# A change to a kernel

A Trainium2 kernel in Tile. Each change is traced through the code before it is run; then its result is given, and at the end why.

## The inputs

From the reference program:

~~~python
D_MODEL = 1024
BATCH = 1
SEQ = 256
DEPTH = 1
DEC_BATCH = 1
DEC_SEQ = 256
PAST_LEN = 128
GRID_W = 64
NA_HEADS = 16
NA_HEAD_DIM = 64
NA_WIDTH = NA_HEADS * NA_HEAD_DIM
WIN_R = 8
WIN_C = 16
QCB = WIN_C
KCB = 2 * WIN_C
NCB = GRID_W // QCB
SSD_EXPAND = 2
D_INNER = SSD_EXPAND * D_MODEL
SSD_HEAD_DIM = 64
SSD_HEADS = D_INNER // SSD_HEAD_DIM
SSD_GROUPS = 8
SSD_STATE = 128
SSD_CONV = 5
SSD_CHUNK = 128
CONV_CH = D_INNER + 2 * SSD_GROUPS * SSD_STATE
MEM_TOKENS = 256
MEM_HEADS = 4
MEM_HEAD_DIM = 256
MEM_WIDTH = MEM_HEADS * MEM_HEAD_DIM
N_BRANCH = 3
D_FF = 2816
IN_SIZES = (NA_WIDTH, NA_WIDTH, NA_WIDTH, MEM_WIDTH, D_INNER, CONV_CH, 2 * SSD_HEADS, N_BRANCH * D_MODEL)
IN_WIDTH = 3 * NA_WIDTH + MEM_WIDTH + D_INNER + CONV_CH + 2 * SSD_HEADS + N_BRANCH * D_MODEL
RMS_EPS = 1e-6
NEG_INF = -1e30
kernel_name = 'hybrid_na_ssd_memory_encoder'
_first_inputs = setup_inputs
_narrow_inputs = setup_inputs
~~~

The reference program's inputs, by name, type and shape:

~~~text
x_prompt: float32 [1, 256, 1024]
x_sample: float32 [1, 256, 1024]
mem_prompt: float32 [1, 256, 1024]
mem_sample: float32 [1, 256, 1024]
ffn1_norm: float32 [1, 1024]
ffn1_w_gate: float32 [1, 1024, 2816]
ffn1_w_up: float32 [1, 1024, 2816]
ffn1_w_down: float32 [1, 2816, 1024]
mix_norm: float32 [1, 1024]
w_in: float32 [1, 1024, 13376]
na_q_norm: float32 [1, 64]
na_k_norm: float32 [1, 64]
na_rpb: float32 [1, 16, 15, 31]
conv_w: float32 [1, 5, 4096]
conv_b: float32 [1, 4096]
dt_bias_f: float32 [1, 32]
dt_bias_b: float32 [1, 32]
a_log_f: float32 [1, 32]
a_log_b: float32 [1, 32]
ssd_d: float32 [1, 32]
ssd_norm: float32 [1, 2048]
mem_norm: float32 [1, 1024]
w_mem_kv: float32 [1, 1024, 2048]
mem_q_norm: float32 [1, 256]
mem_k_norm: float32 [1, 256]
w_br_na: float32 [1, 1024, 1024]
w_br_ssd: float32 [1, 2048, 1024]
w_br_mem: float32 [1, 1024, 1024]
w_out: float32 [1, 1024, 1024]
ffn2_norm: float32 [1, 1024]
ffn2_w_gate: float32 [1, 1024, 2816]
ffn2_w_up: float32 [1, 1024, 2816]
ffn2_w_down: float32 [1, 2816, 1024]
~~~

## The kernel

This version passes the check below. Parts that the changes do not touch are left out, as marked.

~~~python
from collections import deque
import numpy as np
import concourse.bass as bass
from concourse import mybir
F32 = mybir.dt.float32
F32R = mybir.dt.float32r
I32 = mybir.dt.int32
AF = mybir.ActivationFunctionType
ALU = mybir.AluOpType
AX = mybir.AxisListType
PSUM = bass.MemoryType.PSUM
D = 1024
NT = 512
KD = 8
DFF = 2816
HALF = 11
EPS = 1e-6
MAGIC = float(0x5F3759DF)
NEG = -1e30
KEY0 = (0, 8, 24, 32)
STRIP0 = (16, 8, 8, 0)
COL_V, COL_QM, COL_Z, COL_X, COL_B, COL_C, COL_DT, COL_G = (
    2048, 3072, 4096, 6144, 8192, 9216, 10240, 10304)
def make_plan():
    s = []
    def a(kind, key, mat, col, ks=((0, 8),), m=128):
        s.append((kind, key, [(mat, k0, nk, col, m) for k0, nk in ks]))
    def quad(kind, q, mat, col):
        for c in range(4):
            s.append((kind, (q, c), [(mat, 2 * c, 2, col, 512)]))
# ... lines 31 to 38 left out
    def gate(br, j):
        a("gate", (br, j), "w_in", COL_G + 1024 * ("na", "ssd", "mem").index(br) + 128 * j)
    def branch(br, j):
        a("br", (br, j), "w_br_" + br, 128 * j, ks=((0, 8), (8, 8)) if br == "ssd" else ((0, 8),))
# ... lines 43 to 45 left out
    quad("vm", 0, "w_mem_kv", 1024)
    quad("vm", 1, "w_mem_kv", 1536)
    quad("qm", 0, "w_in", COL_QM)
    quad("qm", 1, "w_in", COL_QM + 512)
    quad("v", 0, "w_in", COL_V)
    quad("v", 1, "w_in", COL_V + 512)
    for hf in range(2):
        quad("q", hf, "w_in", 512 * hf)
        quad("k", hf, "w_in", 1024 + 512 * hf)
    for j in range(8):
# ... lines 56 to 68 stand in the diff
        gate("ssd", j)
    for j in range(8):
        branch("ssd", j)
    for m in range(8):
        a("wo", m, "w_out", m * 128)
    ffn("ffn2")
    return s
PLAN = make_plan()
CHUNKS = [c for _, _, cs in PLAN for c in cs]
OFFS = np.concatenate([[0], np.cumsum([128 * nk * m for _, _, nk, _, m in CHUNKS])])
WTOTAL = int(OFFS[-1])
PCOLS = {}
_n = 0
for _name, _w in (("ffn1", 8), ("mix", 8), ("mem", 8), ("ffn2", 8), ("cw", 160), ("cb", 32), ("qn", 1), ("kn", 1),
                  ("mqn", 2), ("mkn", 2), ("sn", 16), ("dd", 16), ("dtb", 1), ("al", 1)):
# ... lines 84 to 90 stand in the diff
        nc = self.nc
        self.T, self.V, self.S, self.G = nc.tensor, nc.vector, nc.scalar, nc.gpsimd
        pool = lambda name, bufs, **kw: ctx.enter_context(tc.tile_pool(name=name, bufs=bufs, **kw))
        self.pc = pool("pc", 1)
        self.pg = pool("pg", 67)
        self.pb = pool("pb", 6)
        self.pw = pool("pw", 3)
        self.ps_ = pool("psm", 12)
        self.pm = pool("pm", 5, space=PSUM)
        self.pd = pool("pd", 3, space=PSUM)
        self.dr = pool("dr", 1, space=bass.MemoryType.DRAM)
        self.uid = 0
# ... lines 103 to 109 stand in the diff
        self.uid += 1
        return f"{p}{self.uid}"
    def g(self, dt=F32, p="g", shape=(128, 512)):
        return self.pg.tile(list(shape), dt, tag="g", name=self.name(p))
    def big(self, p="b"):
        return self.pb.tile([128, 1024], F32, tag="b", name=self.name(p))
    def small(self, n, p="s"):
        return self.ps_.tile([128, n], F32, tag="s%d" % (8 if n <= 8 else 32), name=self.name(p))
    def bank(self, p="m"):
        return self.pm.tile([128, 512], F32, tag="m", name=self.name(p))
    def sbank(self, p="d"):
        return self.pd.tile([128, 512], F32, tag="d", name=self.name(p))
# ... lines 122 to 136 stand in the diff
        self.tt(lo, x, hi.bitcast(F32), ALU.subtract)
    def split_tile(self, x, p):
        hi, lo = self.g(F32R, p + "h"), self.g(F32R, p + "l")
        self.S.copy(hi, x)
        self.sub_hi(lo, x, hi)
        return hi, lo
    def split_gain(self, x, gain, p):
        hi, lo = self.g(F32R, p + "h"), self.g(F32R, p + "l")
        self.act(hi, x, AF.Copy, scale=gain)
        self.stt(lo, x, gain, hi.bitcast(F32), ALU.mult, ALU.subtract)
# ... lines 147 to 158 stand in the diff
            i = self.n_dma
            _, _, nk, _, m = CHUNKS[i]
            if m == 64 or m == 128 or m == 512:
                n = nk * m
            t = self.pw.tile([128, 1024], F32, tag="raw", name=self.name("wr"))
            src = self.a["w"][int(OFFS[i]):int(OFFS[i + 1])].rearrange("(p n) -> p n", p=128)
            self.nc.sync.dma_start(out=t[:, :n], in_=src)
            self.raw[i] = t
            self.n_dma += 1
            if self.n_dma - self.n_split > 2:
                break
        while self.n_split < min(ci + 3, len(CHUNKS)):
            i = self.n_split
            _, _, nk, _, m = CHUNKS[i]
            n = nk * m
            if i not in self.raw:
                self.ahead(ci)
                continue
            t = self.raw.pop(i)
            hi = self.pw.tile([128, 1024], F32R, tag="hi", name=self.name("wh"))
            lo = self.pw.tile([128, 1024], F32R, tag="lo", name=self.name("wl"))
            self.S.copy(hi[:, :n], t[:, :n])
            self.tt(lo[:, :n], t[:, :n], hi[:, :n].bitcast(F32), ALU.subtract)
            v = lambda z: z[:, :n].rearrange("p (k m) -> p k m", k=nk)
            self.split[i] = (v(hi), v(lo))
# ... lines 184 to 207 stand in the diff
            f()
    def run(self):
        self.setup()
        ci = 0
        for kind, key, chunks in PLAN:
            pre = getattr(self, "pre_" + kind, None)
            if pre:
                pre(key)
            evac = getattr(self, "do_" + kind)(key, list(range(ci, ci + len(chunks))))
            ci += len(chunks)
            if not self.hold:
# ... lines 219 to 225 stand in the diff
        self.consts = self.pc.tile([128, NCONST], F32, name="consts")
        self.params = self.pc.tile([128, NPAR], F32, name="params")
        S = self.S
        S.dma_start(out=self.params, in_=self.a["params"])
        self.x = []
        for k in range(KD):
            t = self.g(p="x")
            S.dma_start(out=t, in_=self.a["xT"][:, k, :])
# ... lines 234 to 243 stand in the diff
        self.scr_x = self.dr.tile([KD, 128, NT], F32, name="scr_x")
        self.scr_v = self.dr.tile([NT, D], F32, name="scr_v")
        self.scr_r = self.dr.tile([2, 32, 2, 256], F32, name="scr_r")
        self.scr_o = self.dr.tile([16, 128, NT], F32, name="scr_o")
        self.ahead(-1)
        self.xs_start("ffn1")
        for k in range(KD):
            self.x_tile(k)
        c0 = PCOLS["sn"]
        self.ts(self.half, self.params[:, c0:c0 + 32], 0.5, ALU.mult)
    def xs_start(self, which):
        self.xg, self.acc, self.gname = [], None, which
    def sq_tile(self, x):
        q = self.g(p="sq")
        self.act(q, x, AF.Square)
        if self.acc is None:
            self.acc = q
        else:
            self.tt(self.acc, self.acc, q, ALU.add)
    def x_tile(self, k):
        self.xg.append(self.split_gain(self.x[k], self.par(self.gname, k), "xg"))
        self.sq_tile(self.x[k])
# ... lines 266 to 282 stand in the diff
            self.T.matmul(ps[:, s], self.ones, dg[:, s], start=True, stop=True)
        return ps
    def t_R(self, acc):
        ps = self.rows_to_cols(acc)
        dg = self.spread(self.rsqrt(ps[:, 0:4], 4, 1.0 / D))
        yield
        ps = self.spread_mm(dg)
        self.R = self.g(p="R")
        self.V.tensor_copy(self.R, ps)
        self.hold = False
    def unit(self, cis, xs, m=128):
        ps = self.bank()
        n = sum(CHUNKS[c][2] for c in cis)
        i = 0
        for c in cis:
            self.ahead(c)
            wh, wl = self.split.pop(c)
            for kk in range(CHUNKS[c][2]):
                xh, xl = xs[i]
                self.T.matmul(ps[:m], wh[:, kk, :], xh, start=i == 0, stop=False)
                self.T.matmul(ps[:m], wh[:, kk, :], xl, start=False, stop=False)
                self.T.matmul(ps[:m], wl[:, kk, :], xh, start=False, stop=i == n - 1)
                i += 1
        return ps
    def quad(self, key, cis, xs):
        _, c = key
        if c == 0:
            self.qb = [self.bank("q") for _ in range(4)]
        ci, = cis
        self.ahead(ci)
        wh, wl = self.split.pop(ci)
        order = [(kk, t) for kk in range(2) for t in range(4)] if c < 3 else [(kk, t) for t in range(4) for kk in range(2)]
        for kk, t in order:
            k = 2 * c + kk
            xh, xl = (z[:, t * 128:(t + 1) * 128] for z in xs[k])
            self.T.matmul(self.qb[t], xh, wh[:, kk, :], start=k == 0, stop=False)
            self.T.matmul(self.qb[t], xl, wh[:, kk, :], start=False, stop=False)
            self.T.matmul(self.qb[t], xh, wl[:, kk, :], start=False, stop=k == KD - 1)
        return self.qb if c == 3 else None
    def do_g(self, key, cis):
# ... lines 323 to 325 left out
        ps = self.unit(cis, self.xg)
        def evac():
            t = self.g(p="gp")
            self.tt(t, ps, self.R, ALU.mult)
            s = self.g(p="sl")
            self.act(s, t, AF.Silu)
            self.tt(s, s, self.R, ALU.mult)
            self.sR = s
        return evac
    def do_u(self, key, cis):
        f, j = key
        ps = self.unit(cis, self.xg)
        def evac():
            t = self.g(p="h")
            self.tt(t, ps, self.sR, ALU.mult)
            self.h.append(self.split_tile(t, "h"))
        return evac
    def pre_d(self, key):
        f, hf, m = key
# ... lines 345 to 351 stand in the diff
        f, hf, m = key
        ps = self.unit(cis, self.h)
        def evac():
            x = self.x[m]
            self.stt(x, ps, 0.5, x, ALU.mult, ALU.add)
            if hf == 1:
                if f == "ffn1":
                    self.sq_tile(x)
                    if m == 7:
                        self.later("u", self.t_u(self.acc))
                else:
                    self.G.dma_start(out=self.a["out"][m], in_=x)
        return evac
    def t_mem(self):
# ... lines 366 to 372 stand in the diff
        for k in range(KD):
            self.mg.append(self.split_gain(raw[k], self.par("mem", k), "mg"))
            q = self.g(p="mq")
            self.act(q, raw[k], AF.Square)
            if acc is None:
                acc = q
            else:
                self.tt(acc, acc, q, ALU.add)
# ... lines 381 to 386 stand in the diff
        yield from self.t_R(acc)
        yield
        self.u = []
        for k in range(KD):
            t = self.g(p="ut")
            self.stt(t, self.x[k], self.par("mix", k), self.R, ALU.mult, ALU.mult)
            self.u.append(self.split_tile(t, "u"))
            self.G.dma_start(out=self.scr_x[k], in_=self.x[k])
            if k % 2:
                yield
# ... lines 397 to 399 left out
    def do_km(self, key, cis):
        qb = self.quad(key, cis, self.mg)
        if qb is None:
            return None
        q = key[0]
        def evac():
            raw = []
            for t in range(4):
                r = self.g(p="kr")
                self.act(r, qb[t], AF.Copy, scale=self.rm[:, t:t + 1])
                raw.append(r)
            self.later(("km", q), self.t_qkm(raw, "mkn", self.o.setdefault("km", {}), q))
        return evac
    def do_vm(self, key, cis):
        qb = self.quad(key, cis, self.mg)
        if qb is None:
            return None
        def evac():
            for t in range(4):
                r = self.g(p="vm")
                self.act(r, qb[t], AF.Copy, scale=self.rm[:, t:t + 1])
# ... lines 421 to 424 left out
    def do_qm(self, key, cis):
        qb = self.quad(key, cis, self.u)
        if qb is None:
            return None
        q = key[0]
        def evac():
            raw = []
            for t in range(4):
                r = self.g(p="qr")
                self.S.copy(r, qb[t])
                raw.append(r)
            self.later(("qm", q), self.t_qkm(raw, "mqn", self.o.setdefault("qm", {}), q))
            for h in (2 * q, 2 * q + 1):
                for b in range(2):
                    self.later(("am", h, b), self.t_am(h, b), (("qm", q), ("km", q)))
        return evac
    def t_qkm(self, raw, gain, dst, q):
        ss = self.small(8, "ss")
        for t in range(4):
            for h in range(2):
# ... lines 445 to 450 stand in the diff
                self.ts(v, v, r[:, 2 * t + h:2 * t + h + 1], ALU.mult)
        yield
        for ct in range(4):
            ps = self.sbank("tr")
            for t in range(4):
                s = slice(t * 128, (t + 1) * 128)
                self.T.transpose(ps[:, s], raw[t][:, ct * 128:(ct + 1) * 128], self.ident)
            o = self.g(p="qkT")
            self.ts(o, ps, self.par(gain, ct % 2), ALU.mult)
            dst[4 * q + ct] = o
            if ct % 2:
                yield
    def t_am(self, h, b):
        qT, kT = self.o["qm"], self.o["km"]
        bs = slice(b * 256, (b + 1) * 256)
        ps = self.sbank("am")
        for qt in range(2):
            for ct in range(2):
                self.T.matmul(ps[:, qt * 256:(qt + 1) * 256],
                              qT[2 * h + ct][:, b * 256 + qt * 128:b * 256 + (qt + 1) * 128],
                              kT[2 * h + ct][:, bs], start=ct == 0, stop=ct == 1)
        mx, nm, sm, rc = (self.small(2, "mx") for _ in range(4))
        self.V.tensor_reduce(out=mx, in_=ps.rearrange("p (q k) -> p q k", q=2), op=ALU.max, axis=AX.X)
        self.ts(nm, mx, -1.0 / 16, ALU.mult)
        p = self.g(p="pm")
        for qt in range(2):
            self.act(p[:, qt * 256:(qt + 1) * 256], ps[:, qt * 256:(qt + 1) * 256], AF.Exp,
                     scale=1.0 / 16, bias=nm[:, qt:qt + 1], accum_out=sm[:, qt:qt + 1])
        self.V.reciprocal(rc, sm)
        for qt in range(2):
            v = p[:, qt * 256:(qt + 1) * 256]
            self.ts(v, v, rc[:, qt:qt + 1], ALU.mult)
        yield
        ps = self.sbank("amT")
        for kt in range(2):
            for qt in range(2):
                self.T.transpose(ps[:, kt * 256 + qt * 128:kt * 256 + (qt + 1) * 128],
                                 p[:, qt * 256 + kt * 128:qt * 256 + (kt + 1) * 128], self.ident)
        pT = self.g(p="pmT")
        self.S.copy(pT, ps)
        yield
        ps = self.sbank("amo")
        for ct in range(2):
            c0 = (h % 2) * 256 + ct * 128
            for kt in range(2):
                self.T.matmul(ps[:, ct * 256:(ct + 1) * 256], self.o[("vm", h // 2, 2 * b + kt)][:, c0:c0 + 128],
                              pT[:, kt * 256:(kt + 1) * 256], start=kt == 0, stop=kt == 1)
        for ct in range(2):
            k = ("om", 2 * h + ct)
            if k not in self.o:
                self.o[k] = (self.g(F32R, "omh"), self.g(F32R, "oml"))
            hi, lo = self.o[k]
            v = ps[:, ct * 256:(ct + 1) * 256]
            self.S.copy(hi[:, bs], v)
            self.sub_hi(lo[:, bs], v, hi[:, bs])
    def do_v(self, key, cis):
        qb = self.quad(key, cis, self.u)
        if qb is None:
            return None
        q = key[0]
        def evac():
# ... lines 512 to 518 stand in the diff
        if qb is None:
            return None
        q = key[0]
        def evac():
            raw = []
            for t in range(4):
                r = self.g(p=which + "r")
                self.S.copy(r, qb[t])
                raw.append(r)
            self.o[(which, q)] = raw
            self.later((which, q), self.t_qkn(raw))
            if which == "k":
                for pr in range(4 * q, 4 * q + 4):
                    self.later(("na", pr), self.t_na(pr), (("q", q), ("k", q)))
        return evac
    def do_k(self, key, cis):
        return self.do_q(key, cis, "k")
    def t_qkn(self, raw):
        ss = self.small(32, "ns")
        for t in range(4):
            j = self.g(p="jn")
            self.act(j, raw[t], AF.Square)
# ... lines 541 to 546 stand in the diff
    def t_na(self, pr):
        V, S, T = self.V, self.S, self.T
        hf, lp = divmod(pr, 4)
        vt = self.big("nv").rearrange("p (b n c) -> p b n c", b=2, n=4)
        sv = self.scr_v
# ... lines 552 to 560 stand in the diff
        ps = self.sbank("qT")
        for t in range(4):
            T.transpose(ps[:, t * 128:(t + 1) * 128], self.o[("q", hf)][t][:, cs], self.ident)
        qv = qbd.rearrange("p (b n h r c) -> p b n h r c", b=2, n=4, h=2, r=4)
        pv = ps.rearrange("p (b r n c) -> p b n r c", b=2, r=4, n=4)
        for h in range(2):
            rows = slice(64 * h, 64 * h + 64)
            for b in range(2):
                for n in range(0, 4, 4):
                    self.ts(qv[rows, b, :, h, :, :], pv[rows, b], self.par("qn", 0, rows), ALU.mult)
        yield
        ps = self.sbank("kT")
        for t in range(4):
            T.transpose(ps[:, t * 128:(t + 1) * 128], self.o[("k", hf)][t][:, cs], self.ident)
        kT = self.g(p="kT")
        self.act(kT, ps, AF.Copy, scale=self.par("kn"))
        bias = self.g(p="bi")
        bv = bias.rearrange("p (n r k) -> p n r k", n=4, r=4)
        sv4 = st[:, :192].rearrange("p (r k) -> p r k", r=4)
        for n in range(4):
            self.tt(bv[:, n], sv4[:, :, STRIP0[n]:STRIP0[n] + 32],
                    self.namask[:, n:n + 1, :].to_broadcast([128, 4, 32]), ALU.add)
        yield
        hi, lo = self.g(F32R, "onh"), self.g(F32R, "onl")
        self.o[("on", pr)] = (hi, lo)
        q4 = qbd.rearrange("p (b n q) -> p b n q", b=2, n=4)
        for b in range(2):
            ps = self.sbank("ns")
            kv = kT[:, b * 256:(b + 1) * 256].rearrange("p (r k) -> p r k", r=4)
            for n in range(4):
                T.matmul(ps[:, n * 128:(n + 1) * 128].rearrange("p (r k) -> p r k", r=4), q4[:, b, n, :],
                         kv[:, :, KEY0[n]:KEY0[n] + 32], start=True, stop=True)
            t_ = self.g(p="nt")
            self.stt(t_, ps, 0.125, bias, ALU.mult, ALU.add)
            mx, sm, rc = (self.small(4, "nm") for _ in range(3))
            V.tensor_reduce(out=mx, in_=t_.rearrange("p (n k) -> p n k", n=4), op=ALU.max, axis=AX.X, negate=True)
            for n in range(4):
                v = t_[:, n * 128:(n + 1) * 128]
                self.act(v, v, AF.Exp, bias=mx[:, n:n + 1], accum_out=sm[:, n:n + 1])
            V.reciprocal(rc, sm)
            for n in range(4):
                v = t_[:, n * 128:(n + 1) * 128]
                self.ts(v, v, rc[:, n:n + 1], ALU.mult)
            yield
            ps = self.sbank("nT")
            for n in range(4):
                T.transpose(ps[:, n * 128:(n + 1) * 128], t_[:, n * 128:(n + 1) * 128], self.ident)
            pT = self.g(p="npT")
            S.copy(pT, ps)
            yield
            ps = self.sbank("no")
            for n in range(4):
                T.matmul(ps[:, n * 128:(n + 1) * 128], vt[:, b, n, :], pT[:, n * 128:(n + 1) * 128], start=True, stop=True)
            for h in range(2):
                rows = slice(64 * h, 64 * h + 64)
                ov = ps[rows].rearrange("p (n h q) -> p n h q", n=4, h=2)[:, :, h, :].rearrange("p n (r c) -> p n r c", r=4)
                dst = lambda z: z[rows, b * 256:(b + 1) * 256].rearrange("p (r n c) -> p n r c", r=4, n=4)
                S.copy(dst(hi), ov)
                self.tt(dst(lo), ov, dst(hi).bitcast(F32), ALU.subtract)
            if b == 0:
                yield
    def do_gate(self, key, cis):
        br, j = key
        ps = self.unit(cis, self.u)
        def evac():
            t = self.g(p="tg")
            self.act(t, ps, AF.Tanh, scale=0.5)
            self.o[("gate", br, j)] = t
        return evac
    def pre_br(self, key):
# ... lines 631 to 633 left out
        if br == "mem":
            self.require(*[("am", h, b) for h in range(4) for b in range(2)])
            self.xo = [self.o.pop(("om", k)) for k in range(8)]
        elif br == "na":
            self.require(*[("na", p) for p in range(8)])
            self.xo = [self.o.pop(("on", k)) for k in range(8)]
        else:
            self.evacuate()
            self.u = None
            self.require("os")
            self.xo = self.os
# ... lines 645 to 651 stand in the diff
        ps = self.unit(cis, self.xo)
        def evac():
            t = self.o.pop(("gate", br, j))
            if br == "mem":
                self.merged[j] = self.g(p="mg")
                self.stt(self.merged[j], t, 1.0, ps, ALU.add, ALU.mult)
                return
            self.stt(t, t, 1.0, ps, ALU.add, ALU.mult)
            m = self.merged[j]
            self.tt(m, m, t, ALU.add)
            if br == "ssd":
# ... lines 663 to 669 left out
    def do_wo(self, m, cis):
        ps = self.unit(cis, self.merged)
        def evac():
            self.stt(self.x[m], ps, 0.5, self.x[m], ALU.mult, ALU.add)
# ... lines 674 to 679 left out
    def do_dt(self, key, cis):
        ps = self.unit(cis, self.u, m=64)
        def evac():
            self.later("dt", self.t_dt(ps))
        return evac
    def t_dt(self, ps):
        V, S, T = self.V, self.S, self.T
        r = slice(0, 64)
        v, m, e, z, w = (self.g(p="dt") for _ in range(5))
        self.act(v[r], ps[r], AF.Identity, bias=self.par("dtb", 0, r))
        self.ts(m[r], v[r], 0.0, ALU.max)
        self.stt(e[r], v[r], -1.0, v[r], ALU.mult, ALU.min)
        self.act(e[r], e[r], AF.Exp)
        self.ts(w[r], e[r], 2.0, ALU.add)
        V.reciprocal(w[r], w[r])
        self.tt(z[r], e[r], w[r], ALU.mult)
        yield
        self.tt(w[r], z[r], z[r], ALU.mult)
        self.ts(e[r], w[r], 1.0 / 15, ALU.mult)
        for k in (13, 11, 9, 7, 5, 3):
            self.stt(e[r], e[r], 1.0 / k, w[r], ALU.add, ALU.mult)
        self.stt(e[r], e[r], 1.0, z[r], ALU.add, ALU.mult)
        self.stt(v[r], e[r], 2.0, m[r], ALU.mult, ALU.add)
        ea = self.small(2, "ea")
        self.act(ea[r, 0:1], self.par("al", 0, r), AF.Exp)
        self.ts(w[r], v[r], ea[r, 0:1], ALU.mult, -1.0, ALU.mult)
        yield
        ps = self.sbank("dtT")
        for t in range(4):
            s = slice(t * 128, (t + 1) * 128)
            T.transpose(ps[:, t * 128:t * 128 + 64], v[r, s], self.ident[r, 0:64])
            T.transpose(ps[:, t * 128 + 64:(t + 1) * 128], w[r, s], self.ident[r, 0:64])
        tk = self.pc.tile([128, 4, 128], F32, name="tokd")
        V.tensor_copy(tk.rearrange("p t c -> p (t c)"), ps)
        self.tok = tk
        yield
# ... lines 716 to 724 stand in the diff
        for d in range(2):
# ... lines 726 to 736 stand in the diff
        def evac():
            y = self.g(p="cv")
            cw = lambda k: self.par("cw", 5 * ct + k)
            self.act(y, ps, AF.Identity, scale=cw(2), bias=self.par("cb", ct))
            yv, pv = (z.rearrange("p (b l) -> p b l", b=2) for z in (y, ps))
            for k in (0, 1, 3, 4):
                d = k - 2
                o = slice(max(0, -d), 256 - max(0, d))
                i = slice(max(0, d), 256 - max(0, -d))
                self.stt(yv[:, :, o], pv[:, :, i], cw(k), yv[:, :, o], ALU.mult, ALU.add)
            t = self.g(p="ct")
# ... lines 748 to 753 stand in the diff
        ps = self.unit(cis, self.u)
        def evac():
            t = self.g(p="zt")
# ... lines 757 to 774 stand in the diff
        for i in range(2):
            ps = self.sbank("xT")
            for t in range(4):
                s = slice(t * 128, (t + 1) * 128)
                T.transpose(ps[:, s], xs[i][:, s], self.ident)
            x = self.g(p="xt")
# ... lines 781 to 855 stand in the diff
            self.later("os", self.t_os())
    def t_os(self):
# ... lines 858 to 864 stand in the diff
def layer_kernel(tc, aps):
    from contextlib import ExitStack
    with ExitStack() as ctx:
        lay = Layer(tc, ctx, aps)
        with tc.manual_schedule():
            lay.run()
def layout(inp):
    f = lambda n: np.asarray(inp[n], dtype=np.float32)
    mats = {n: f(n)[0] for n in ("ffn1_w_gate", "ffn1_w_up", "ffn1_w_down", "w_in", "w_mem_kv", "w_br_na", "w_br_ssd",
                                 "w_br_mem", "w_out", "ffn2_w_gate", "ffn2_w_up", "ffn2_w_down")}
    w = np.empty((WTOTAL,), np.float32)
    for (mat, k0, nk, col, m), o0, o1 in zip(CHUNKS, OFFS[:-1], OFFS[1:]):
        blk = mats[mat][k0 * 128:(k0 + nk) * 128, col:col + m].reshape(nk, 128, m)
        w[o0:o1].reshape(128, nk, m)[:] = blk.transpose(1, 0, 2)
    def chan(a, b):
        t = np.concatenate([f(a)[0], f(b)[0]], axis=0).T
        return np.ascontiguousarray(t.reshape(KD, 128, NT).transpose(1, 0, 2))
    p = np.zeros((128, NPAR), np.float32)
    def put(name, arr):
        p[:arr.shape[0], PCOLS[name]:PCOLS[name] + arr.shape[1]] = arr
    cols = lambda v: v.reshape(-1, 128).T
# ... lines 886 to 889 left out
    put("cw", f("conv_w")[0].reshape(5, 32, 128).transpose(2, 1, 0).reshape(128, 160))
    put("cb", cols(f("conv_b")[0]))
    put("qn", np.tile(f("na_q_norm")[0], 2)[:, None])
    put("kn", np.tile(f("na_k_norm")[0], 2)[:, None])
    put("mqn", cols(f("mem_q_norm")[0]))
    put("mkn", cols(f("mem_k_norm")[0]))
    put("sn", cols(f("ssd_norm")[0]))
    put("dd", cols(np.repeat(f("ssd_d")[0], 64)))
    put("dtb", np.concatenate([f("dt_bias_f")[0], f("dt_bias_b")[0]])[:, None])
    put("al", np.concatenate([f("a_log_f")[0], f("a_log_b")[0]])[:, None])
# ... lines 900 to 906 stand in the diff
    qcol = n[None, :] * 16 + (i % 16)[:, None]
# ... lines 908 to 914 stand in the diff
    rel = np.clip(np.arange(48)[None] - (i % 16)[:, None] - 1, 0, 30)
    row = np.arange(4)[None] - r[:, None] + 7
    strip = np.stack([rpb[(2 * pr + h)[:, None, None], row[:, :, None], rel[:, None, :]] for pr in range(8)])
    return {"w": w, "xT": chan("x_prompt", "x_sample"), "memT": chan("mem_prompt", "mem_sample"), "params": p,
            "consts": c, "strip": np.ascontiguousarray(strip.reshape(8, 128, 192))}
def build(arrays):
    import concourse.bacc as bacc
    import concourse.tile as tile
    nc = bacc.Bacc("TRN2", target_bir_lowering=False, num_devices=1)
# ... lines 924 to 928 left out
def kernel(**inputs):
# ... lines 930 to 933 left out
    y = np.asarray(r.results[0]["out_0"]).reshape(D, NT)
    t = np.ascontiguousarray(y.T)
    return t[None, :256].copy(), t[None, 256:].copy()
~~~

## The check

Each version is built for the chip and then run in the instruction-level simulator with its race detector on. The run must end, and the outputs must be finite and agree with the reference within bounds. A version can fail by a data race, a semaphore race, a deadlock, NaN or inf, wrong values, a read of memory that it has not written, or a refusal by the build. The simulator fills memory that was never written with NaN and refuses most reads of bytes that still belong to an earlier tile. Tile gives a tile its slot at its first write; tiles of one tag take their slots in the order in which the code first writes them, while other ready work may be reordered; a deadlock over slots is found when the kernel is built. The race detector takes semaphore waits and drains, with what follows from them, as order. Queue order serves between TensorE's matmuls and transposes, except in the row-tile case below; on another engine it does not order a compute instruction's write after an earlier compute instruction's read, whatever the distance. It also counts as data races, when nothing orders them, two engines on one PSUM bank and 32-partition quadrant, reads included; two matmuls from different row tiles of one tiling mode into one bank and quadrant; and two Pool instructions in which different Q7 cores both read or both write the same 16 partitions, the cores being counted from each operand's start partition. A wait on an engine's compute instruction covers its earlier compute instructions. Most reads of SBUF or PSUM bytes last written under another tensor's name are refused, padding included.

## Change 1, to the kernel above

~~~diff
--- before.py
+++ after.py
@@ -56,13 +56,14 @@
         gate("mem", j)
         branch("mem", j)
     a("dt", 0, "w_in", COL_DT, m=64)
+    light = [(f, j) for j in range(8) for f in (gate, branch)]
     for g in range(8):
-        a("conv", (g, 16 + g), "w_in", COL_B + 128 * g)
-        a("conv", (g, 24 + g), "w_in", COL_C + 128 * g)
-        gate("na", g)
-        a("conv", (g, 2 * g), "w_in", COL_X + 256 * g)
-        a("conv", (g, 2 * g + 1), "w_in", COL_X + 256 * g + 128)
-        branch("na", g)
+        for i, (ct, col) in enumerate(((16 + g, COL_B + 128 * g), (24 + g, COL_C + 128 * g), (2 * g, COL_X + 256 * g),
+                                       (2 * g + 1, COL_X + 256 * g + 128))):
+            a("conv", (g, ct), "w_in", col)
+            if i in (0, 2) and light:
+                f, j = light.pop(0)
+                f("na", j)
         a("z", (g, 0), "w_in", COL_Z + 256 * g)
         a("z", (g, 1), "w_in", COL_Z + 256 * g + 128)
     for j in range(8):
@@ -84,7 +85,7 @@
     PCOLS[_name] = _n
     _n += _w
 NPAR = _n
-NCONST = 128 * 7
+NCONST = 128 * 6
 class Layer:
     def __init__(self, tc, ctx, aps):
         self.tc, self.nc, self.a = tc, tc.nc, aps
@@ -103,7 +104,8 @@
         self.pending = []
         self.hold = False
         self.queue, self.active, self.done = deque(), [], set()
-        self.width, self.steps = 2, 2
+        self.width = 3
+        self.chain = deque()
         self.raw, self.split = {}, {}
         self.n_dma = self.n_split = 0
     def name(self, p):
@@ -122,15 +124,22 @@
     def par(self, name, i=0, rows=slice(0, 128)):
         c = PCOLS[name] + i
         return self.params[rows, c:c + 1]
+    def link(self, n=1):
+        while n and self.chain:
+            self.chain.popleft()()
+            n -= 1
     def tt(self, out, a, b, op):
         self.V.tensor_tensor(out=out, in0=a, in1=b, op=op)
+        self.link()
     def ts(self, out, a, s1, op0, s2=None, op1=None):
         if op1 is None:
             self.V.tensor_scalar(out=out, in0=a, scalar1=s1, scalar2=None, op0=op0)
         else:
             self.V.tensor_scalar(out=out, in0=a, scalar1=s1, scalar2=s2, op0=op0, op1=op1)
+        self.link()
     def stt(self, out, a, s, b, op0, op1):
         self.V.scalar_tensor_tensor(out=out, in0=a, scalar=s, in1=b, op0=op0, op1=op1)
+        self.link()
     def act(self, out, x, f, **kw):
         self.S.activation(out=out, in_=x, func=f, **kw)
     def sub_hi(self, lo, x, hi):
@@ -147,12 +156,14 @@
         return hi, lo
     def rsqrt(self, src, n, inv):
         v, y, t = self.small(n, "v"), self.small(n, "y"), self.small(n, "t")
-        self.ts(v, src, inv, ALU.mult, EPS, ALU.add)
-        self.ts(y.bitcast(I32), v.bitcast(I32), -0.5, ALU.mult, MAGIC, ALU.add)
+        V, add = self.V, self.chain.append
+        add(lambda: V.tensor_scalar(out=v, in0=src, scalar1=inv, scalar2=EPS, op0=ALU.mult, op1=ALU.add))
+        add(lambda: V.tensor_scalar(out=y.bitcast(I32), in0=v.bitcast(I32), scalar1=-0.5, scalar2=MAGIC,
+                                    op0=ALU.mult, op1=ALU.add))
         for _ in range(3):
-            self.tt(t, y, y, ALU.mult)
-            self.stt(t, t, -0.5, v, ALU.mult, ALU.mult)
-            self.stt(y, t, 1.5, y, ALU.add, ALU.mult)
+            add(lambda: V.tensor_tensor(out=t, in0=y, in1=y, op=ALU.mult))
+            add(lambda: V.scalar_tensor_tensor(out=t, in0=t, scalar=-0.5, in1=v, op0=ALU.mult, op1=ALU.mult))
+            add(lambda: V.scalar_tensor_tensor(out=y, in0=t, scalar=1.5, in1=y, op0=ALU.add, op1=ALU.mult))
         return y
     def ahead(self, ci):
         while self.n_dma < min(ci + 5, len(CHUNKS)):
@@ -184,24 +195,25 @@
             self.n_split += 1
     def later(self, key, gen, need=()):
         self.queue.append((key, gen, need))
-    def step(self, n):
-        for _ in range(n):
-            while len(self.active) < self.width and self.queue and all(k in self.done for k in self.queue[0][2]):
-                key, gen, _ = self.queue.popleft()
-                self.active.append((key, gen))
-            if not self.active:
-                return
-            key, gen = self.active.pop(0)
+    def step(self):
+        for item in list(self.active) + [None] * self.width:
+            if item is None:
+                if len(self.active) >= self.width or not self.queue:
+                    return
+                if not all(k in self.done for k in self.queue[0][2]):
+                    return
+                item = self.queue.popleft()
+                self.active.append(item)
             try:
-                next(gen)
-                self.active.append((key, gen))
+                next(item[1])
             except StopIteration:
-                self.done.add(key)
+                self.done.add(item[0])
+                self.active.remove(item)
     def require(self, *keys):
         while not all(k in self.done for k in keys):
             if self.pending:
                 self.evacuate()
-            self.step(1)
+            self.step()
     def evacuate(self):
         p, self.pending = self.pending, []
         for f in p:
@@ -219,7 +231,7 @@
                 self.evacuate()
             if evac:
                 self.pending.append(evac)
-            self.step(self.steps)
+            self.step()
         self.evacuate()
     def setup(self):
         nc = self.nc
@@ -234,10 +246,9 @@
             self.x.append(t)
         S.dma_start(out=self.consts, in_=self.a["consts"])
         c = lambda i, n=1: self.consts[:, 128 * i:128 * (i + n)]
-        self.ident, self.ones, self.le, self.ge, self.legel, self.gt, self.lt = (
-            c(0), c(1), c(2), c(3), c(2, 2), c(4), c(5))
-        self.namask = c(6).rearrange("p (n k) -> p n k", n=4)
-        self.lots = self.pc.tile([128, 4, 96], F32, name="lots")
+        self.ident, self.ones, self.le, self.ge, self.lege, self.gele = c(0), c(1), c(2), c(3), c(2, 2), c(3, 2)
+        self.namask = c(5).rearrange("p (n k) -> p n k", n=4)
+        self.lots = self.pc.tile([128, 4, 64], F32, name="lots")
         self.half = self.pc.tile([128, 32], F32, name="half")
         self.merged = [None] * 8
         self.o = {}
@@ -266,17 +277,21 @@
         if k == KD - 1:
             self.hold = True
             self.later(("R", self.gname), self.t_R(self.acc), ())
-    def rows_to_cols(self, acc):
+    def rows_to_cols(self, *accs):
         ps = self.sbank("sum")
         for t in range(4):
-            self.T.matmul(ps[:, t:t + 1], acc[:, t * 128:(t + 1) * 128], self.ones[:, 0:1], start=True, stop=True)
+            for i, acc in enumerate(accs):
+                self.T.matmul(ps[:, t:t + 1], acc[:, t * 128:(t + 1) * 128], self.ones[:, 0:1],
+                              start=i == 0, stop=i == len(accs) - 1)
         return ps
     def spread(self, col):
         dg = self.g(p="dg")
         for t in range(4):
-            self.ts(dg[:, t * 128:(t + 1) * 128], self.ident, col[:, t:t + 1], ALU.mult)
+            self.chain.append(lambda t=t: self.V.tensor_scalar(
+                out=dg[:, t * 128:(t + 1) * 128], in0=self.ident, scalar1=col[:, t:t + 1], scalar2=None, op0=ALU.mult))
         return dg
     def spread_mm(self, dg):
+        self.link(99)
         ps = self.sbank("R")
         for t in range(4):
             s = slice(t * 128, (t + 1) * 128)
@@ -345,7 +360,6 @@
         if m == 0:
             self.evacuate()
             if f == "ffn1" and hf == 1:
-                self.width, self.steps = 1, 2
                 self.later("mem", self.t_mem())
                 self.acc = None
     def do_d(self, key, cis):
@@ -366,7 +380,7 @@
         raw = []
         for k in range(KD):
             t = self.g(p="mr")
-            self.G.dma_start(out=t, in_=self.a["memT"][:, k, :])
+            self.nc.sync.dma_start(out=t, in_=self.a["memT"][:, k, :])
             raw.append(t)
         yield
         self.mg, acc = [], None
@@ -381,6 +395,7 @@
             yield
         ps = self.rows_to_cols(acc)
         y = self.rsqrt(ps[:, 0:4], 4, 1.0 / D)
+        self.link(99)
         self.rm = self.pc.tile([128, 4], F32, name="rm")
         self.V.tensor_copy(self.rm, y)
     def t_u(self, acc):
@@ -445,6 +460,7 @@
                 j = self.g(p="jk")
                 self.act(j[:, :256], raw[t][:, h * 256:(h + 1) * 256], AF.Square, accum_out=ss[:, 2 * t + h:2 * t + h + 1])
         r = self.rsqrt(ss, 8, 1.0 / 256)
+        self.link(99)
         for t in range(4):
             for h in range(2):
                 v = raw[t][:, h * 256:(h + 1) * 256]
@@ -512,7 +528,7 @@
             for t in range(4):
                 r = self.g(p="vr")
                 self.S.copy(r, qb[t])
-                self.G.dma_start(out=self.scr_v[t * 128:(t + 1) * 128, q * 512:(q + 1) * 512], in_=r)
+                self.S.dma_start(out=self.scr_v[t * 128:(t + 1) * 128, q * 512:(q + 1) * 512], in_=r)
         return evac
     def do_q(self, key, cis, which="q"):
         qb = self.quad(key, cis, self.u)
@@ -541,6 +557,7 @@
             self.V.tensor_reduce(out=ss[:, 8 * t:8 * t + 8], in_=j.rearrange("p (h d) -> p h d", h=8), op=ALU.add, axis=AX.X)
         yield
         r = self.rsqrt(ss, 32, 1.0 / 64)
+        self.link(99)
         for t in range(4):
             v = raw[t].rearrange("p (h d) -> p h d", h=8)
             self.tt(v, v, r[:, 8 * t:8 * t + 8].unsqueeze(2).to_broadcast([128, 8, 64]), ALU.mult)
@@ -552,9 +569,9 @@
         for b in range(2):
             for n in range(4):
                 src = bass.AP(sv.tensor, sv.offset + (b * 256 + KEY0[n]) * D + pr * 128, [[64 * D, 4], [D, 32], [1, 128]])
-                self.G.dma_start(out=vt[:, b, n, :], in_=src)
+                self.nc.sync.dma_start(out=vt[:, b, n, :], in_=src)
         st = self.g(p="st")
-        self.G.dma_start(out=st[:, :192], in_=self.a["strip"][pr])
+        self.nc.sync.dma_start(out=st[:, :192], in_=self.a["strip"][pr])
         qbd = self.big("qbd")
         self.G.memset(qbd, 0.0)
         cs = slice(lp * 128, (lp + 1) * 128)
@@ -645,7 +662,7 @@
             self.x = []
             for k in range(KD):
                 t = self.g(p="x2")
-                self.G.dma_start(out=t, in_=self.scr_x[k])
+                self.nc.sync.dma_start(out=t, in_=self.scr_x[k])
                 self.x.append(t)
     def do_br(self, key, cis):
         br, j = key
@@ -716,9 +733,10 @@
         rs = self.g(p="rs").rearrange("p (b l) -> p b l", b=2)
         for b in range(2):
             ps = self.sbank("row")
+            pv = ps.rearrange("p (c d l) -> p c d l", c=2, d=2)
             for c in range(2):
-                T.matmul(ps[r, c * 256:(c + 1) * 256], tk[:, 2 * b + c, 64:128], self.legel, start=True, stop=True)
-            pv = ps.rearrange("p (c d l) -> p c d l", c=2, d=2)
+                T.matmul(pv[r, c], tk[:, 2 * b + c, 64:128], self.lege, start=True, stop=False)
+                T.matmul(pv[r, c, 1 - c], tk[:, 2 * b + 1 - c, 64:128], self.ones, start=False, stop=True)
             for d in range(2):
                 q = slice(32 * d, 32 * d + 32)
                 V.tensor_copy(rs[q, b, :].rearrange("p (c l) -> p c l", c=2), pv[q, :, d, :])
@@ -726,11 +744,15 @@
             self.G.dma_start(out=self.scr_r[:, :, d, :].rearrange("b h l -> h b l"), in_=rs[32 * d:32 * d + 32])
         yield
         ps = self.sbank("loc")
-        pv = ps[:, :384].rearrange("p (t c) -> p t c", t=4)
-        for t in range(4):
-            for i, (tri, d) in enumerate(((self.le, 0), (self.ge, 1), (self.lt, 1) if t % 2 else (self.gt, 0))):
-                T.matmul(pv[:, t, 32 * i:32 * i + 32], tri, tk[:, t, 64 + 32 * d:96 + 32 * d], start=True, stop=True)
-        V.tensor_copy(self.lots, pv)
+        pv = ps[:, :256].rearrange("p (t c) -> p t c", t=4)
+        for t in range(4):
+            for d, tri in enumerate((self.le, self.ge)):
+                o, i = pv[:, t, 32 * d:32 * d + 32], slice(64 + 32 * d, 96 + 32 * d)
+                other = t % 2 != d
+                T.matmul(o, tri, tk[:, t, i], start=True, stop=not other)
+                if other:
+                    T.matmul(o, self.ones, tk[:, t ^ 1, i], start=False, stop=True)
+        self.ts(self.lots, pv, -1.0, ALU.mult)
     def do_conv(self, key, cis):
         g, ct = key
         ps = self.unit(cis, self.u)
@@ -748,6 +770,8 @@
             self.act(t, y, AF.Tanh, scale=0.5)
             self.stt(y, t, 1.0, y, ALU.add, ALU.mult)
             self.o[("cv", ct)] = y
+            if ct == 2 * g + 1:
+                self.later(("ssd", g), self.t_ssd(g), ("dt",))
         return evac
     def do_z(self, key, cis):
         g, i = key
@@ -757,18 +781,17 @@
             self.act(t, ps, AF.Tanh, scale=0.5)
             self.stt(t, t, 1.0, ps, ALU.add, ALU.mult)
             self.o[("z", g, i)] = t
-            if i == 1:
-                self.later(("ssd", g), self.t_ssd(g), ("dt",))
         return evac
     def rows(self, g, i, b):
         t = self.big("rw")
         sr = self.scr_r
         src = bass.AP(sr.tensor, sr.offset + (b * 32 + 4 * g + 2 * i) * 512, [[0, 128], [1, 1024]])
-        self.G.dma_start(out=t, in_=src)
+        self.nc.sync.dma_start(out=t, in_=src)
         return t.rearrange("p (h d l) -> p h d l", h=2, d=2)
     def t_ssd(self, g):
         V, S, T = self.V, self.S, self.T
-        rw = {(0, 0): self.rows(g, 0, 0)}
+        order = [(0, 0), (0, 1), (1, 0), (1, 1)]
+        rw = {order[0]: self.rows(g, 0, 0), order[1]: self.rows(g, 0, 1)}
         xs = [self.o.pop(("cv", 2 * g + i)) for i in range(2)]
         bm, cm = self.o.pop(("cv", 16 + g)), self.o.pop(("cv", 24 + g))
         xt = []
@@ -781,75 +804,75 @@
             S.copy(x, ps)
             xt.append(x)
         yield
-        rw[(0, 1)] = self.rows(g, 0, 1)
-        ca, cb = [], self.g(p="cbb").rearrange("p (b c l) -> p b c l", b=2, c=2)
+        ca, cb = [], self.g(p="cb").rearrange("p (b c l) -> p b c l", b=2, c=2)
+        two = lambda m: m.rearrange("p (c l) -> p c l", c=2)
         for b in range(2):
             ps = self.sbank("CB")
             for st in range(2):
                 T.matmul(ps[:, st * 256:(st + 1) * 256], bm[:, b * 256 + st * 128:b * 256 + (st + 1) * 128],
                          cm[:, b * 256:(b + 1) * 256], start=True, stop=True)
             pv = ps.rearrange("p (k l) -> p k l", k=4)
-            c = self.g(p="cba").rearrange("p (k l) -> p k l", k=4)
-            tri = lambda m: m.unsqueeze(1).to_broadcast([128, 2, 128])
-            self.stt(c[:, 0:4:3, :], pv[:, 0:4:3, :], 0.125, tri(self.le), ALU.mult, ALU.mult)
-            self.stt(cb[:, b], pv[:, 0:4:3, :], 0.125, tri(self.ge), ALU.mult, ALU.mult)
+            c = self.g(p="ca").rearrange("p (k l) -> p k l", k=4)
+            self.stt(c[:, 0:4:3, :], pv[:, 0:4:3, :], 0.125, two(self.lege), ALU.mult, ALU.mult)
+            self.stt(cb[:, b], pv[:, 0:4:3, :], 0.125, two(self.gele), ALU.mult, ALU.mult)
             self.act(c[:, 1:3, :], pv[:, 1:3, :], AF.Copy, scale=0.125)
             ca.append(c)
         yield
-        y = []
-        order = [(0, 0), (0, 1), (1, 0), (1, 1)]
-        pend = None
-        for n, (i, b) in enumerate(order):
-            if n + 2 < 4:
-                rw[order[n + 2]] = self.rows(g, *order[n + 2])
-            r = rw.pop((i, b))
-            ws = []
+        def weights(i, b):
+            r, out = rw.pop((i, b)), []
             for hp in range(2):
                 h = 4 * g + 2 * i + hp
                 t0, t1 = 2 * b, 2 * b + 1
                 dt = lambda t, d: self.tok[:, t, 32 * d + h:32 * d + h + 1]
-                lc = lambda t, k: self.lots[:, t, 32 * k + h:32 * k + h + 1]
-                e, f = (self.g(p="ef").rearrange("p (k l) -> p k l", k=4) for _ in range(2))
+                lc = lambda t, d: self.lots[:, t, 32 * d + h:32 * d + h + 1]
+                e, f = self.g(p="e"), self.g(p="f").rearrange("p (k l) -> p k l", k=4)
+                e2 = self.g(p="e2")[:, :256]
                 rf, rb = r[:, hp, 0, :], r[:, hp, 1, :]
-                a, z = slice(0, 128), slice(128, 256)
-                self.ts(e[:, 0], rf[:, a], lc(t0, 0), ALU.subtract)
-                self.ts(e[:, 3], rf[:, z], lc(t1, 0), ALU.subtract)
-                self.ts(e[:, 1], rf[:, z], lc(t0, 2), ALU.add)
-                self.ts(e[:, 2], rb[:, a], lc(t1, 2), ALU.add)
-                self.stt(e[:, 0], rb[:, a], lc(t0, 1), e[:, 0], ALU.subtract, ALU.min)
-                self.stt(e[:, 3], rb[:, z], lc(t1, 1), e[:, 3], ALU.subtract, ALU.min)
-                self.act(e, e, AF.Exp)
+                self.act(e[:, :256], rf, AF.Exp, bias=lc(t0, 0))
+                self.act(e[:, 256:], rb, AF.Exp, bias=lc(t1, 1))
+                self.act(e2[:, :128], rb[:, :128], AF.Exp, bias=lc(t0, 1))
+                self.act(e2[:, 128:], rf[:, 128:], AF.Exp, bias=lc(t1, 0))
                 self.ts(f[:, 0:2], ca[b][:, 0:2], dt(t0, 0), ALU.mult)
-                self.ts(f[:, 2], ca[b][:, 2], dt(t1, 1), ALU.mult)
-                self.ts(f[:, 3], ca[b][:, 3], dt(t1, 0), ALU.mult)
+                self.ts(f[:, 2:4], ca[b][:, 2:4], dt(t1, 1), ALU.mult)
                 self.stt(f[:, 0], cb[:, b, 0], dt(t0, 1), f[:, 0], ALU.mult, ALU.add)
-                self.stt(f[:, 3], cb[:, b, 1], dt(t1, 1), f[:, 3], ALU.mult, ALU.add)
-                self.tt(f, f, e, ALU.mult)
-                ws.append(f)
-            yield
-            if b == 0:
-                yb = self.sbank("y")
-            for st in range(2):
-                for hp in range(2):
-                    T.matmul(yb[64 * hp:64 * hp + 64, b * 256:(b + 1) * 256],
-                             xt[i][:, (2 * b + st) * 128 + 64 * hp:(2 * b + st) * 128 + 64 * hp + 64],
-                             ws[hp][:, 2 * st:2 * st + 2, :], start=st == 0, stop=st == 1)
-            if b == 1:
+                self.stt(f[:, 3], cb[:, b, 1], dt(t1, 0), f[:, 3], ALU.mult, ALU.add)
+                ev = e.rearrange("p (k l) -> p k l", k=4)
+                self.tt(ev[:, 0:4:3, :], ev[:, 0:4:3, :], two(e2), ALU.min)
+                self.tt(f, f, ev, ALU.mult)
+                out.append(f)
+            return out
+        ws, y = {}, []
+        yb = None
+        for n in range(6):
+            if n < 2:
+                rw[order[n + 2]] = self.rows(g, *order[n + 2])
+            if n >= 2:
+                i, b = order[n - 2]
+                w = ws.pop((i, b))
+                if b == 0:
+                    yb = self.sbank("y")
+                for st in range(2):
+                    for hp in range(2):
+                        T.matmul(yb[64 * hp:64 * hp + 64, b * 256:(b + 1) * 256],
+                                 xt[i][:, (2 * b + st) * 128 + 64 * hp:(2 * b + st) * 128 + 64 * hp + 64],
+                                 w[hp][:, 2 * st:2 * st + 2, :], start=st == 0, stop=st == 1)
+            if n < 4:
+                ws[order[n]] = weights(*order[n])
+            if n in (3, 5):
                 v = xs[i]
                 c = 16 + 2 * g + i
                 self.stt(v, v, self.half[:, c:c + 1], yb, ALU.mult, ALU.add)
                 self.tt(v, v, self.o.pop(("z", g, i)), ALU.mult)
                 q = self.g(p="yq")
                 self.act(q, v, AF.Square)
-                y.append((v, q))
-        self.tt(y[0][1], y[0][1], y[1][1], ALU.add)
-        yield
-        ps = self.rows_to_cols(y[0][1])
+                y.append(q)
+            yield
+        ps = self.rows_to_cols(*y)
         dg = self.spread(self.rsqrt(ps[:, 0:4], 4, 1.0 / 1024))
         yield
         ps = self.spread_mm(dg)
         for i in range(2):
-            v = y[i][0]
+            v = xs[i]
             self.stt(v, v, self.half[:, 2 * g + i:2 * g + i + 1], ps, ALU.mult, ALU.mult)
             self.G.dma_start(out=self.scr_o[2 * g + i], in_=v)
         if g == 7:
@@ -858,7 +881,7 @@
         self.os = []
         for k in range(16):
             t = self.g(p="or")
-            self.G.dma_start(out=t, in_=self.scr_o[k])
+            self.nc.sync.dma_start(out=t, in_=self.scr_o[k])
             self.os.append(self.split_tile(t, "os"))
             if k % 2:
                 yield
@@ -900,7 +923,7 @@
     i = np.arange(128)
     c = np.zeros((128, NCONST), np.float32)
     tri = [i[:, None] == i[None], np.ones((128, 128)), i[:, None] <= i[None], i[:, None] >= i[None],
-           i[:, None] > i[None], i[:, None] < i[None]]
+           i[:, None] <= i[None]]
     for k, t in enumerate(tri):
         c[:, 128 * k:128 * (k + 1)] = t
     n, kc = np.arange(4), np.arange(32)
@@ -908,7 +931,7 @@
     kcol = np.array(KEY0)[:, None] + kc[None]
     start = np.clip(qcol - 8, 0, 48)
     ok = (kcol[None] >= start[:, :, None]) & (kcol[None] < start[:, :, None] + 16)
-    c[:, 768:896] = np.where(ok, 0.0, NEG).reshape(128, 128)
+    c[:, 640:768] = np.where(ok, 0.0, NEG).reshape(128, 128)
     rpb = f("na_rpb")[0]
     h = i // 64
     r = i // 16 % 4
~~~

### Trace

1. The hunks in order.
- PLAN: the order of entries inside a group, with "na" gates and branches taken from `light`.
- `NCONST`: 896 to 768.
- Scheduler: `width = 3`, one pass per plan entry.
- `chain`/`link`: Vector instructions deferred in `rsqrt` and `spread`.
- `lots`: 96 to 64 columns. Constants become `lege`, `gele`, and the mask moves to column 640.
- `rows_to_cols(*accs)` accumulates in PSUM.
- Several loads move from `G` to sync, and the `scr_v` store moves to `S`.
- `t_dt`: cumulative sums run over 256 tokens.
- `do_conv` queues `t_ssd` in place of `do_z`.
- `t_ssd`: new weights and a six-trip pipeline over tags "g", "b", "d".
- `layout`: matching constants.

2. Plan. `light` holds 16 items, two taken per g, so gate na g and branch na g still fall in group g. `t_ssd(g)` is queued by the evacuation of conv 2g+1, during entry z(g,0). z(g,0) is evacuated one entry later and z(g,1) two later. `self.o.pop(("z", g, i))` comes at n=3, the sixth `next`. `require` evacuates pending work first. The keys are present.

3. Chain. Is any consumer emitted before its producer? `rsqrt` adds 8 closures and `spread` 4. `t_R` and `t_ssd` yield, then `spread_mm` runs `self.link(99)` before reading `dg`. `t_mem`, `t_qkm` and `t_qkn` link before using the result. Three full chains make 36, below 99. `lambda t=t` binds its index. Closures call `V` directly, so nothing recurses. Program order is right.

4. PSUM tag "d", 3 slots. Across a yield a generator keeps at most one bank: `yb` after n=2 or n=4, or "sum" until its first closure is emitted. With `width` 3, two others keep at most two, leaving one for transient use. `t_R` releases "sum" before taking "R". During `hold`, `do_g` and `do_u` take two of the 5 "m" banks, and the second step sets `self.hold = False`. No cycle.

5. Tag "b", 6 slots. Three `t_na` hold `vt` and `qbd`, exactly 6, and a successor starts only after one finishes. `t_ssd` takes 10 `next` calls and groups arrive every 8 entries, so at most two overlap. Its rows peak at 3 each: two at the start, a third at n=0 before `rw.pop`, again at n=1, then fewer. At most 6.

6. Tag "g", 67 slots. Let T=0 be the entry that evacuates k half 0. na0-2 run T=1..8, na3 T=8..15, na4-5 T=9..16, na6 T=15..22, na7 T=16..23. `hi` and `lo` take slots at the fifth `next`. At T=13: u 16, om 16, raw half 1 is 8, on 12, merged 2, gate 1, workers about 7, giving 62. Half-1 raws are read last at T=17. At T=20: 32 + 16 + 6 + about 6 = 60. In the SSD phase: u 16, merged 8, on 16, one group about 15, next conv tiles and temporaries about 7, giving 62. Close, but under 67. The constant pool shrinks, so space is no question.

7. Cumulative rows. `T.matmul(pv[r, c], ..., self.lege, start=True, stop=False)` writes 256 columns. The second matmul adds the other chunk's total to `pv[r, c, 1 - c]`: c=0 adds chunk 1 to the suffix sum, c=1 adds chunk 0 to the prefix sum. Does the next `start` damage c=0? The Trainium skill's PSUM page says it clears bits but not data, and c=0 has had its last addition by then. The missing `stop` on the other half has no effect on hardware by the same page. In "loc" each 32-column group closes before the next starts. `other = t % 2 != d` adds chunk t^1 to d=0 for odd t and to d=1 for even t. Rows and `lots` agree, with `lots` negated.

8. Masks. `lege` is (le, ge). `gele` is c(3), c(4) = (ge, le), and `tri` has le at index 4. Block 0: le with dt(t0,0), ge with dt(t0,1). Block 3: ge with dt(t1,1), le with dt(t1,0). Blocks 1 and 2 use forward t0 and backward t1. All match the old sums. The mask sits at 640..768, which is `c(5)`.

9. Exponentials. The old code took `ALU.subtract, ALU.min` and only then `AF.Exp`, so every argument was at most 0. Now `self.act(e[:, :256], rf, AF.Exp, bias=lc(t0, 0))` runs over all 256 targets. For target l before source s in chunk 0 the argument is prefix(l) - prefix(s). `w = v * ea * -1` is negative, so this is the positive sum of dt·A over tokens l+1..s. At l=0, s=127 that is 127 terms. The block-3 half of `e[:, 256:]` and both halves of `e2` do the same in their unused triangles.

10. Does it overflow? fp32 exp leaves range near 88.7, so 127 terms averaging 0.70 suffice. dt is a softplus and A is `exp(al)`. With A = 1 and a softplus of values near 0, the mean is about 0.7 to 0.8, at the edge. A head with A of several crosses it with dt near 0.1 to 0.2. The draws of `a_log` and `dt_bias` are not printed, so the magnitude stays likely rather than certain.

11. Is the infinity removed? `self.tt(ev[:, 0:4:3, :], ev[:, 0:4:3, :], two(e2), ALU.min)` pairs each growing entry with the other direction's value, which is at most 1. The final product is finite and correct. The infinity still stands in `e` or `e2` as an Activation output before that minimum, and the check counts inf on the way. The scalar page says exp of +Inf gives +Inf and offers no clamp below it.

12. Queues. Loads on sync follow their DRAM writers through Tile's dependencies. `scr_r` and `scr_v` are written by earlier program instructions, so a wait at the head of sync for weights behind it makes no cycle. `rows_to_cols(*y)` pairs `start=i == 0` with the last `stop` column by column.

13. Weighing. Slots, banks, masks, cumulative sums and deferred instructions close. What remains is exp taken before the minimum, with arguments that sum 127 positive decays. It would be met in the first `t_ssd`. The forecast is inf on the way, with a pass possible if the drawn decays are small or only outputs are tested for finiteness.

Verdict before the run: it produces NaN or inf (chance of passing: 45 in 100).

### Result

The version produced NaN or inf.

~~~text
NonfiniteError: dt.float32@rw1293_6780_set:[[1024, 128], [1, 256]]_acted has 3807 nonfinite elements, 11.6180419921875%
~~~

## Trying a fix

Steps 9 to 11 found it: `rw1293_6780` with 256 columns is `rf` or `rb` entering `AF.Exp`, and 3807 of 32768 elements, 11.618 percent, overflow before `ALU.min`. All four Exp calls share the slip, so the minimum has to be taken on the exponents.

~~~diff
--- before.py
+++ after.py
@@ -829,14 +829,15 @@
                 e2 = self.g(p="e2")[:, :256]
                 rf, rb = r[:, hp, 0, :], r[:, hp, 1, :]
-                self.act(e[:, :256], rf, AF.Exp, bias=lc(t0, 0))
-                self.act(e[:, 256:], rb, AF.Exp, bias=lc(t1, 1))
-                self.act(e2[:, :128], rb[:, :128], AF.Exp, bias=lc(t0, 1))
-                self.act(e2[:, 128:], rf[:, 128:], AF.Exp, bias=lc(t1, 0))
+                self.act(e[:, :256], rf, AF.Identity, bias=lc(t0, 0))
+                self.act(e[:, 256:], rb, AF.Identity, bias=lc(t1, 1))
+                self.act(e2[:, :128], rb[:, :128], AF.Identity, bias=lc(t0, 1))
+                self.act(e2[:, 128:], rf[:, 128:], AF.Identity, bias=lc(t1, 0))
+                ev = e.rearrange("p (k l) -> p k l", k=4)
+                self.tt(ev[:, 0:4:3, :], ev[:, 0:4:3, :], two(e2), ALU.min)
+                self.act(e, e, AF.Exp)
                 self.ts(f[:, 0:2], ca[b][:, 0:2], dt(t0, 0), ALU.mult)
                 self.ts(f[:, 2:4], ca[b][:, 2:4], dt(t1, 1), ALU.mult)
                 self.stt(f[:, 0], cb[:, b, 0], dt(t0, 1), f[:, 0], ALU.mult, ALU.add)
                 self.stt(f[:, 3], cb[:, b, 1], dt(t1, 0), f[:, 3], ALU.mult, ALU.add)
-                ev = e.rearrange("p (k l) -> p k l", k=4)
-                self.tt(ev[:, 0:4:3, :], ev[:, 0:4:3, :], two(e2), ALU.min)
                 self.tt(f, f, ev, ALU.mult)
                 out.append(f)
~~~

Blocks 0 and 3 take the smaller of the two directions' exponents, blocks 1 and 2 carry only decaying ones, so Exp sees arguments at or below rounding error. No tile, bank or Vector instruction is added, and `e2` is free sooner. The remaining risks are rounding in sums over 256 tokens and a fault in the SSD phase that the stop hid; a pass is likely. Chance of passing: 88 in 100.

The patched version passed the check.

The run confirms the repair under this check; the patched version was not run on a chip. It removes what the check refuses: no exponential is taken before the minimum. Exp grows with its argument, so the minimum before exp selects the same direction as the minimum after it, and the weights are the same but for rounding. The patch therefore likely only quiets the check. It gives up direct exponentials from the `rw` tile: each head now uses five Activation instructions in place of four, the last in place on `e` after the minimum. The printed SSD lines show no fifth place to mend.

## Why change 1 failed

The deciding rule comes from the message and the code's arithmetic: the check refuses a nonfinite intermediate even where a later instruction would discard it. A minimum taken after exp bounds only the result.

Before the change the `ALU.subtract, ALU.min` pair bounded the arguments of blocks 0 and 3, and blocks 1 and 2 only decay.

On a chip the later min with a value at most 1 should discard the overflow before any multiply, so likely only the checker objects; not run.

The trace in hindsight. The forecast was right; steps 9 to 11 decided it.

Step 3 is false in "`rsqrt` adds 8 closures" and "Three full chains make 36". `rsqrt` adds 2 + 3·3 = 11, with `spread` 15, and three chains make 45, still below 99.

Step 11 is false in "offers no clamp below it": the Trainium skill's page on ScalarE activation LUTs says that the profile stage can clamp out-of-range inputs.

Step 10's magnitude rested on inputs whose draws are not printed; the result settles that the decays are large enough. Step 13's "first `t_ssd`" is not shown by the message. Step 6's slot tally is partly estimated; the patched version keeps the same tiles and was built, so no slot deadlock arises there.

To carry over. When a change moves exp ahead of the min that bounded its argument, work out the argument over the masked or discarded triangle too, because the checker inspects intermediates that a later min or mask would remove.
